# A change to a kernel

A Trainium2 kernel in raw Bass. Each change is traced through the code before it is run; then its result is given, and at the end why.

## The inputs

From the reference program:

~~~python
D_MODEL = 2048
BATCH = 1
SEQ = 256
DEPTH = 2
GRID_W = 64
CTX_LEN = 256
ROPE_THETA = 10000.0
Q_BLOCK = 128
LN_EPS = 1e-6
RMS_EPS = 1e-6
A_HEADS = 8
A_Q_LORA = 768
A_KV_LORA = 512
A_NOPE = 128
A_ROPE = 64
A_V = 128
A_SCALE = (A_NOPE + A_ROPE) ** -0.5
B_HEADS = 8
B_KV_HEADS = 2
B_GROUP = B_HEADS // B_KV_HEADS
B_HEAD_DIM = 128
B_SCALE = B_HEAD_DIM ** -0.5
A_WIDTH = A_HEADS * A_V
B_WIDTH = B_HEADS * B_HEAD_DIM
ATTN_WIDTH = A_WIDTH + B_WIDTH
ATTN_IN = A_Q_LORA + A_KV_LORA + A_ROPE + B_WIDTH + 2 * B_KV_HEADS * B_HEAD_DIM + ATTN_WIDTH
C_EXPAND = 2
C_WIDTH = C_EXPAND * D_MODEL
C_GROUPS = 16
C_GROUP_DIM = C_WIDTH // C_GROUPS
N_EVEN = (DEPTH + 1) // 2
N_ODD = DEPTH // 2
DEEPNORM_ALPHA = (2.0 * DEPTH) ** 0.25
DEEPNORM_BETA = (8.0 * DEPTH) ** -0.25
DEPTH_2 = 1
CHUNK = 64
D_MIX = D_MODEL
D_CONV = D_MIX // 2
D_SSM = D_MIX - D_CONV
CONV_WIDTH = 31
SSM_GROUP = 16
SSM_GROUPS = D_SSM // SSM_GROUP
SSM_STATE = 64
N_MEM = 256
MEM_HEADS = 4
EPS = 1e-6
def setup_inputs(seed=0):
    out = dict(first_inputs(seed))
    for name, value in second_inputs(seed + 1).items():
        if name != "x":
            out[name + "_2"] = value
    return out
def setup_inputs(seed=0):
    import zlib
    import numpy as np
    out = dict(_drawn_inputs(seed))
    spreads = {}
    factors = {'ctx': 7.685,
     'c_ctx': 4.068,
     'ada_b': 8.0,
     'ln_b': 3.04,
     'wq_b': 7.668,
     'q_lora_norm': 8.0,
     'kv_lora_norm': 8.0,
     'wkv_b': 3.464,
     'q_norm_b': 8.0,
     'k_norm_b': 8.0,
     'conv_ln_b_2': 4.048,
     'ssm_lam_re_2': 64.0,
     'norm_mem_g_2': 8.0,
     'mem_norm_g_2': 6.256,
     'norm_ffn_g_2': 8.0,
     'peer_w_q_2': 2.935,
     'peer_keys_2': 2.911,
     'peer_u_2': 3.246,
     'peer_v_2': 2.948}
    for name, (base, spread) in spreads.items():
        noise = np.random.default_rng([zlib.crc32(name.encode()), seed]).standard_normal(out[name].shape)
        drawn = base * np.exp(spread * noise) if base else spread * noise
        out[name] = __import__('jax').numpy.asarray(drawn.astype(out[name].dtype))
    for name, factor in factors.items():
        out[name] = (out[name] * factor).astype(out[name].dtype)
    return out
~~~

## The kernel

This version passes the check below. Parts that the changes do not touch are left out, as marked.

~~~python
from contextlib import ExitStack
import numpy as np
import concourse.bass as bass
from concourse import mybir
F32 = mybir.dt.float32
F32R = mybir.dt.float32r
U32 = mybir.dt.uint32
ACT = mybir.ActivationFunctionType
ALU = mybir.AluOpType
AX_X = mybir.AxisListType.X
P = 128
D = 2048
KD = D // P
SEQ = 256
# ... lines 15 to 17 left out
Q_LORA, KV_LORA, ROPE_A, HEADS, HD = 768, 512, 64, 8, 128
# ... lines 19 to 22 left out
D_CONV, TAPS = 1024, 31
NC = D_CONV // P
PAD = TAPS - 1
S_GROUPS, S_DIM, S_STATE = 64, 16, 64
S_TILES = S_GROUPS * S_STATE // P
S_BATCH = 4
# ... lines 29 to 34 left out
K1 = 1024
# ... lines 36 to 53 left out
    def after(self, *names):
        self.value += self.by
        for name in names:
            assert name not in self.c.moments, name
            self.c.moments[name] = (self.sem, self.value)
        return self.sem
class Program:
    def __init__(self, c, eng, name):
        self.c, self.eng, self.name, self.passed = c, eng, name, {}
        self.side, self.rate, self.owed = [], 1, 0.0
    def wait_ge(self, *moments):
        for m in moments:
            if m is None:
                continue
            if isinstance(m, Signal):
                sem, value = m.sem, m.value
            else:
                while m not in self.c.moments:
                    self.c.stuck[self.name] = m
                    yield None
                sem, value = self.c.moments[m]
            if self.passed.get(sem.name, 0) < value:
                self.eng.wait_ge(sem, value)
                self.passed[sem.name] = value
    def aside(self, n=None):
        if n is None:
            self.owed += self.rate
            n = int(self.owed)
            self.owed -= n
            if not n:
                return
        left = n or -1
        while self.side and left:
            for step in self.side[0]:
                if step:
                    left -= 1
                    break
                yield None
            else:
                self.side.pop(0)
class Banks:
    def __init__(self, banks):
        self.banks, self.holder, self.next = banks, [None] * len(banks), 0
# ... lines 97 to 99 left out
        self.tiles, self.rate = tiles, rate
# ... lines 101 to 103 left out
        self.last = len(self.blocks) * self.K - 1
# ... lines 105 to 108 left out
class Core:
    def __init__(self, nc, ctx, I, out):
        self.nc, self.ctx, self.I, self.out = nc, ctx, I, out
# ... lines 112 to 119 left out
        self.ring = self.sb("ring", [P, RING, SLOT])
# ... lines 121 to 131 left out
        self.aux = Banks([self.ps(f"aux{i}") for i in range(4)])
        self.bank = {}
        self.ring_in = [Signal(self, f"ring_in{i}", 16) for i in range(2 * RING)]
        self.pe_full = Signal(self, "pe_bank_full")
# ... lines 136 to 142 left out
        self.a_step = Signal(self, "act_step")
        self.g_step = Signal(self, "pool_step")
# ... lines 145 to 147 left out
        self.scratch = self.sb("scratch", [P, 3584])
# ... lines 149 to 164 left out
        self.E = self.scratch[:, 1536:2560].rearrange("p (e a x) -> p e a x", e=2, a=PH_TILES)
# ... lines 166 to 172 left out
        self.phases = nc.dram_tensor("phases", (S_TILES // S_BATCH, P, 2 * S_BATCH * SEQ), F32, kind="Internal").ap()
# ... lines 174 to 177 left out
    def at(self, first, *shape):
        n = 1
        for s in shape:
            n *= s
        assert first + n <= ARENA, (first, shape)
        ap = self.arena[:, first:first + n]
        if len(shape) == 2:
            return ap.rearrange("p (a b) -> p a b", a=shape[0])
        if len(shape) == 3:
            return ap.rearrange("p (a b c) -> p a b c", a=shape[0], b=shape[1])
        return ap
# ... lines 189 to 193 left out
    def slot(self, load, *shape):
        n = 1
        for s in shape:
            n *= s
        ap = self.flat[:, self.unit_of[load] * UNIT:self.unit_of[load] * UNIT + n]
        return ap.rearrange("p (a b) -> p a b", a=shape[0]) if len(shape) == 2 else ap
# ... lines 200 to 215 left out
def sp_slot(c, load, units=2, at=None):
# ... lines 217 to 233 left out
        program.rate = L.rate
def sp_weights(c, L):
    if L.rate is not None:
        c.sp.rate = L.rate * L.kc / L.every
# ... lines 238 to 247 left out
def pe_bank(c, banks, key):
    i = banks.next
    banks.next = (i + 1) % len(banks.banks)
    if banks.holder[i] is not None:
        yield from c.pe.wait_ge(("free", banks.holder[i]))
    banks.holder[i] = key
    c.bank[key] = banks.banks[i]
    return banks.banks[i]
def pe_rows(c, L, lhs, tiles):
    pe = c.pe
    for n, w in L.blocks:
        banks = {}
# ... lines 260 to 270 left out
                names += [("used", load)] if t == tiles[-1] else []
# ... lines 272 to 274 left out
def pe_cols(c, L, rhs, ready=lambda ch: ()):
    pe = c.pe
    for n, w in L.blocks:
        banks = {}
        for j in range(0, w // P, 2):
            banks[j] = yield from pe_bank(c, c.lin, (L.name, n, j))
        for ch in L.chunks:
# ... lines 282 to 284 left out
            for j in range(w // P):
                o = banks[j - j % 2][:, (j % 2) * SEQ:(j % 2 + 1) * SEQ]
                for k in range(L.kc):
                    mm = c.nc.tensor.matmul(o, wt[:, k, j * P:(j + 1) * P], rhs(ch + k),
                                            start=(ch + k == 0 and j % 2 == 0), stop=(ch + k == L.K - 1),
                                            skip_group_check=True)
# ... lines 291 to 297 left out
    c.nc.vector.tensor_copy(dst, src()).then_inc(c.v_out.after(("free", key)), 1)
# ... lines 299 to 301 left out
def rows_free(L, tiles, n0=None):
    return [("free", (L.name, n, t)) for n, _ in L.blocks for t in tiles]
# ... lines 304 to 308 left out
    load = (L.name, n, k - k % L.kc)
# ... lines 310 to 320 left out
    load = (L.name, n, k - k % L.kc)
# ... lines 322 to 337 left out
def pe_split_rows(c, L, x_names, lhs, x_turn=None, at={}, sums=1):
    pe = c.pe
    begin(pe, L)
    part = L.K // sums
    for n, w in L.blocks:
        for k in range(L.K):
            if k % part == 0:
                banks, keys = [], [(L.name, n, t) + ((0,) if k + part < L.K else ()) for t in range(L.tiles)]
# ... lines 346 to 363 left out
                names += [("used", ("parts", L.name))] if t == L.tiles - 1 and i == L.last else []
# ... lines 365 to 370 left out
def pe_split_cols(c, L, x_name, rhs, x_turn=None, before=None, at={}):
    pe = c.pe
    begin(pe, L)
    for n, w in L.blocks:
        if before is not None:
            yield from before(L.blocks.index((n, w)))
        banks = []
# ... lines 378 to 380 left out
        for k in range(L.K):
# ... lines 382 to 390 left out
            for j in range(w // P):
                o = banks[j // 2][:, (j % 2) * SEQ:(j % 2 + 1) * SEQ]
                b = slice(j * P, (j + 1) * P)
                c.nc.tensor.matmul(o, hi[:, b], rhs(0, k), start=(k == 0 and j % 2 == 0), stop=False,
                                   skip_group_check=True)
                c.nc.tensor.matmul(o, hi[:, b], rhs(1, k), start=False, stop=False, skip_group_check=True)
                mm = c.nc.tensor.matmul(o, lo[:, b], rhs(0, k), start=False, stop=(k == L.K - 1),
                                        skip_group_check=True)
# ... lines 399 to 407 left out
class Job:
    def __init__(self, L, out, x_part=None, side=(), end=None, at={}):
        self.L, self.out, self.x_part, self.side, self.end, self.at = L, out, x_part, side, end, at
# ... lines 411 to 420 left out
        L = job.L
# ... lines 422 to 436 left out
def a_jobs(c, jobs):
    yield from split(c, c.a, a_high_of_weights, jobs)
def v_split(c, L, x_part, out):
    yield from v_jobs(c, [Job(L, out, x_part)])
def a_split(c, L, x_part, out):
    yield from a_jobs(c, [Job(L, out, x_part)])
# ... lines 443 to 446 left out
    for load in c.parts_after:
# ... lines 448 to 454 left out
    for key, ks in turn_banks(name, nk, nt):
        yield from c.pe.wait_ge(*(ready(ks[0]) if callable(ready) else ready))
        bank = yield from pe_bank(c, c.aux, key)
# ... lines 458 to 464 left out
def turned(c, key, a, nt, f=P):
    return c.bank[key][0:f, a * nt * P:(a + 1) * nt * P]
def v_turn_out(c, name, dst, nk, nt, gain=None, shift=None, f=P):
    for b, (key, ks) in enumerate(turn_banks(name, nk, nt)):
# ... lines 469 to 481 left out
    for b, (key, ks) in enumerate(turn_banks(name, nk, nt)):
# ... lines 483 to 496 left out
def v_rstd(c, name, dst, src, mul, tmp, free=()):
    v, x, s = c.v, tmp[0], tmp[1]
    vt, step = c.nc.vector.tensor_tensor, c.v_step
# ... lines 500 to 552 left out
    c.moments[(name, "squares")] = (c.a_step.sem, c.a_step.value)
def v_rms(c, name, squares, tiles=range(NT)):
    t0, t1 = tiles[0], tiles[-1] + 1
# ... lines 556 to 577 left out
        key = ("spread", name, b)
        yield from c.v.wait_ge(("full", key))
        c.nc.vector.tensor_copy(dst[:, b * 512:(b + 1) * 512], c.bank[key][:, :]).then_inc(c.v_out.after(("free", key)), 1)
# ... lines 581 to 584 left out
        key = ("spread", name, b)
        bank = yield from pe_bank(c, c.aux, key)
# ... lines 587 to 592 left out
def idle(n):
    return (True for _ in range(n))
def steps(n, program):
    taken = 0
    for step in program:
# ... lines 598 to 628 left out
    key, j = ("mod", layer, n), n // P
# ... lines 630 to 641 left out
        key = ("mod", layer, n)
        bank = yield from pe_bank(c, c.aux, key)
# ... lines 644 to 652 left out
def a_phases(c):
    a, act, step = c.a, c.nc.scalar.activation, c.a_step
    dt, x, th, cs, sn, t0, t1, t2 = ph_views(c)
# ... lines 656 to 660 left out
    act(t1, th, ACT.Sin, scale=0.5).then_inc(step.after(("ph", "sin")), 1)
def v_phases(c):
    v, step, vt, vs = c.v, c.v_step, c.nc.vector.tensor_tensor, c.nc.vector.tensor_scalar
    dt, x, th, cs, sn, t0, t1, t2 = ph_views(c)
# ... lines 665 to 678 left out
    for part in (p1, p2, p3):
# ... lines 680 to 703 left out
def g_phases(c):
    g, step, pt, copy = c.g, c.g_step, c.nc.gpsimd.tensor_tensor, c.nc.gpsimd.tensor_copy
    dt, x, th, cs, sn, t0, t1, t2 = ph_views(c)
    E, tmp = c.E, c.E_tmp
# ... lines 708 to 710 left out
    for b in range(S_TILES // PH_TILES):
# ... lines 712 to 721 left out
        while n < SEQ:
# ... lines 723 to 733 left out
            C = cn.unsqueeze(2).broadcast_to([P, PH_TILES, n])
# ... lines 735 to 784 left out
    X, steps = c.mem_in, beside_memory()
# ... lines 786 to 804 left out
    nc, v, X, steps = c.nc, c.v, c.mem_in, beside_memory()
# ... lines 806 to 828 left out
    key, j, n = ("mod0", b), b * MOD_WIDTH // P, MOD_WIDTH // P
# ... lines 830 to 838 left out
    name, X = INPUTS[w], c.mem_in
# ... lines 840 to 848 left out
    name, X = INPUTS[w], c.mem_in
# ... lines 850 to 859 left out
    nc, a, X = c.nc, c.a, c.mem_in
# ... lines 861 to 886 left out
    sp.side = [sp_beside(c)]
# ... lines 888 to 890 left out
    sp.owed = 0.0
# ... lines 892 to 896 left out
    pe, X = c.pe, c.mem_in
# ... lines 898 to 902 left out
    pe.side, pe.owed = [pe_beside(c)], 0.0
# ... lines 904 to 908 left out
def v_mem(c):
    v, X = c.v, c.mem_in
# ... lines 911 to 914 left out
    v.side, v.owed = [v_beside(c)], 0.0
# ... lines 916 to 925 left out
    def x_part(q):
# ... lines 927 to 931 left out
    a, nc, X = c.a, c.nc, c.mem_in
# ... lines 933 to 943 left out
    a.side, a.owed = [a_beside(c)], 0.0
# ... lines 945 to 995 left out
        self.squares, self.rope_tmp = c.at(24 * K1, 1024), c.at(25 * K1, 2048)
# ... lines 997 to 1040 left out
    sp, X = c.sp, c.attn
    sp.owed = 0.0
    for L in X.lins:
# ... lines 1044 to 1057 left out
    nc, pe, X = c.nc, c.pe, c.attn
    pe.owed = 0.0
# ... lines 1060 to 1103 left out
        key = ("ka", 2 * g + h)
        bank = yield from pe_bank(c, c.lin, key)
# ... lines 1106 to 1111 left out
        key = ("va", g, t)
        bank = yield from pe_bank(c, c.lin, key)
# ... lines 1114 to 1122 left out
        key = ("scores", h, t)
        bank = yield from pe_bank(c, c.lin, key)
# ... lines 1125 to 1134 left out
        key = ("probT", h, t)
        bank = yield from pe_bank(c, c.aux, key)
# ... lines 1137 to 1142 left out
    key = ("mix", h)
    bank = yield from pe_bank(c, c.aux, key)
# ... lines 1145 to 1150 left out
        mm = c.nc.tensor.matmul(bank[:, 0:SEQ], v, X.probT(n)[:, k, :], start=(k == 0), stop=(k == 3))
    mm.then_inc(c.pe_full.after(("full", key)), 1)
def v_rope(c, x, cos, sin, heads, half, tmp, apart=False):
    vt, step = c.nc.vector.tensor_tensor, c.v_step
    xe = x.rearrange("p h (f two) -> p h f two", two=2)
    x1, x2 = xe[:, :, :, 0], xe[:, :, :, 1]
    C = cos.unsqueeze(1).broadcast_to([P, heads, half])
    S = sin.unsqueeze(1).broadcast_to([P, heads, half])
# ... lines 1159 to 1172 left out
def v_q_norms(c):
    nc, v, X, step = c.nc, c.v, c.attn, c.v_step
    yield True
    yield from v.wait_ge(("q_lora", "squares"), ("normed", "ctx", 1, D - 512))
# ... lines 1177 to 1193 left out
def v_kv_norms(c):
    nc, v, X, step = c.nc, c.v, c.attn, c.v_step
    yield True
    yield from v.wait_ge(("kv_lora", "squares"))
# ... lines 1198 to 1221 left out
def v_head_squares(c, x, heads, at, apart=False):
# ... lines 1223 to 1233 left out
def v_head_norm(c, x, heads, g, at, apart=False):
    step = c.v_step
    r = c.ss[:, 1, at:at + heads]
    c.nc.vector.tensor_tensor(x, x, r.unsqueeze(2).broadcast_to([P, heads, HD]), ALU.mult).then_inc(step.after(), 1)
# ... lines 1238 to 1240 left out
    c.nc.vector.tensor_tensor(x, x, c.qn[:, g, :].unsqueeze(1).broadcast_to([P, heads, HD]), ALU.mult).then_inc(step.after(), 1)
    yield from c.v.wait_ge(step)
def v_rows_tiles(c, L, dst, tiles, ready=()):
# ... lines 1244 to 1250 left out
def a_rows_tiles(c, L, dst, tiles, ready=()):
# ... lines 1252 to 1260 left out
    nc, v, X, step = c.nc, c.v, c.attn, c.v_step
    def z_out(L, ready=()):
# ... lines 1263 to 1269 left out
    v.owed = 0.0
    yield from v_jobs(c, [
        Job(X.z_q, z_out(X.z_q, MEM_STORED)), Job(X.z_qb, z_out(X.z_qb)),
        Job(X.z_kv, z_out(X.z_kv), side=[steps(Q_STEPS, v_q_norms(c))]), Job(X.z_kvb, z_out(X.z_kvb)),
        Job(X.gate0, nothing, side=[steps(KV_STEPS, v_kv_norms(c))], end=turns), Job(X.gate1, nothing),
# ... lines 1275 to 1318 left out
    key = ("probT", head(n), 0)
# ... lines 1320 to 1323 left out
    key = ("mix", head(n))
# ... lines 1325 to 1331 left out
        key = ("scores", h, t)
# ... lines 1333 to 1347 left out
def a_q_norms(c):
    a, nc, X = c.a, c.nc, c.attn
# ... lines 1350 to 1352 left out
    c.moments[("q_lora", "squares")] = (c.a_step.sem, c.a_step.value)
# ... lines 1354 to 1358 left out
def a_kv_norms(c):
    a, nc, X = c.a, c.nc, c.attn
# ... lines 1361 to 1363 left out
    c.moments[("kv_lora", "squares")] = (c.a_step.sem, c.a_step.value)
# ... lines 1365 to 1369 left out
def a_squares_of(c, x, junk, total):
    yield from c.a.wait_ge(c.a_step)
    c.nc.scalar.activation(junk, x, ACT.Square, accum_out=total).then_inc(c.a_step.after(), 1)
def a_attention(c):
    nc, a, X, step = c.nc, c.a, c.attn, c.a_step
# ... lines 1375 to 1377 left out
    def z_out(L, ready=()):
# ... lines 1379 to 1386 left out
    a.owed = 0.0
    yield from a_jobs(c, [
        Job(X.z_q, z_out(X.z_q, MEM_STORED)), Job(X.z_qb, z_out(X.z_qb)),
        Job(X.z_kv, z_out(X.z_kv), side=[steps(Q_STEPS, a_q_norms(c))]), Job(X.z_kvb, z_out(X.z_kvb)),
# ... lines 1391 to 1422 left out
def a_turned_probs(c, X, n):
    key = ("probT", head(n), 1)
    yield from c.a.wait_ge(("full", ("mix", head(n - 2))) if n > 1 else None, ("attn", "q_roped") if n else None,
                           ("full", key))
    c.nc.scalar.copy(X.probT(n)[:, :, P:2 * P], c.bank[key][:, :].rearrange("p (k q) -> p k q", k=4)).then_inc(
# ... lines 1428 to 1440 left out
        key = ("scores", h, t)
# ... lines 1442 to 1445 left out
    def __init__(self, c, L, name, yT, hi, lo, products=None):
        self.L, self.name, self.yT, self.hi, self.lo, self.products = L, name, yT, hi, lo, products
    def lhs(self, a, k, t):
        return (self.hi, self.lo)[a][:, k * SEQ + t * P:k * SEQ + (t + 1) * P]
def v_residual_parts(c, R):
    def x_part(q):
        yield from v_low_of_x(c, R.name, q, R.yT, R.hi, R.lo)
    return x_part
def a_residual_parts(c, R):
    def x_part(q):
# ... lines 1456 to 1459 left out
    nc, v, L = c.nc, c.v, R.L
# ... lines 1461 to 1476 left out
    load = ("gb", layer)
# ... lines 1478 to 1481 left out
def v_post_norm(c, layer, H):
    nc, v, step, load = c.nc, c.v, c.v_step, ("gb", layer)
# ... lines 1484 to 1486 left out
    for t in range(NT):
        nc.vector.scalar_tensor_tensor(out=H[:, t, :], in0=H[:, t, :], scalar=c.mv[:, t, 0:1], in1=gb[:, 0:D],
                                       op0=ALU.subtract, op1=ALU.mult).then_inc(step.after(), 1)
# ... lines 1490 to 1497 left out
        self.L = Lin("w_out_attn", c.I["w_out_attn"][0], 0, D)
# ... lines 1499 to 1576 left out
def v_part_turn(c, name, x, hi, lo, gain=None, shift=None):
    def part(q):
# ... lines 1579 to 1583 left out
def a_part_turn(c, name, x, hi, gain=None, shift=None):
    def part(q):
# ... lines 1586 to 1591 left out
def pe_transform(c, X):
    yield from c.pe.wait_ge(("dft", "in"))
    for b in range(KD // 2):
# ... lines 1595 to 1601 left out
        mm.then_inc(c.pe_full.after(("full", key)), 1)
# ... lines 1603 to 1628 left out
def v_transform_low(c, X, q):
# ... lines 1630 to 1632 left out
    c.nc.vector.tensor_tensor(X.low_part(q), halves(F), halves(hi), ALU.subtract).then_inc(
        c.v_low.after(("low", "f_F", q)), 1)
def a_transform(c, X):
    yield from idle(4)
    for q in range(4):
        yield from c.a.wait_ge(("f_shifted", q))
        c.nc.scalar.copy(X.F_hi[:, q * 1024:(q + 1) * 1024], X.F[:, q % 2, :]).then_inc(
            c.a_high.after(("high", "f_F", q)), 1)
        yield from idle(2)
def pe_channels(c, X, b):
    nc = c.nc
    for g in (2 * b, 2 * b + 1):
# ... lines 1645 to 1656 left out
        mm.then_inc(c.pe_full.after(("full", key)), 1)
def a_channels(c, X, g):
    key = ("dft", g)
    yield from c.a.wait_ge(("full", key), ("f_sums", g - 2) if g > 1 else None)
    c.nc.scalar.copy(X.odd[:, g % 2, :], c.bank[key][:, 2 * SIDE + 4:3 * SIDE + 4]).then_inc(c.a_step.after(("f_odd", g)), 1)
# ... lines 1662 to 1717 left out
def v_fourier(c):
    v, X = c.v, c.fourier
    yield from v_layer_norm(c, "f_x", lambda t: X.H[:, t, :], lambda t: X.xn[:, t, :])
    x_part = v_part_turn(c, "f_x", X.hT, X.hr[0], X.hr[1], gain=lambda k: c.mod[:, 1, 16 + k, 0:1],
                         shift=lambda k: c.mod[:, 1, k, 0:1])
    low, last = v_residual_parts(c, X.R), len(X.u_lin.blocks) - 1
    v.side, v.owed = [v_transform(c, X), v_row_modulation(c, GATE_BLOCKS)], 0.0
    def spread():
        yield from v.wait_ge(("used", ("parts", X.u_lin.name)))
# ... lines 1727 to 1738 left out
def a_fourier(c):
# ... lines 1740 to 1743 left out
    x_part = a_part_turn(c, "f_x", X.hT, X.hr[0], gain=lambda k: c.mod[:, 1, 16 + k, 0:1],
                         shift=lambda k: c.mod[:, 1, k, 0:1])
    silu = a_cols_act(c, X.g_lin, lambda j: X.yT[:, j:j + 2, :], ACT.Silu)
    part, last = a_residual_parts(c, X.R), len(X.u_lin.blocks) - 1
# ... lines 1748 to 1768 left out
class Mixer:
    def __init__(self, c):
# ... lines 1771 to 1775 left out
        self.uT = c.at(4 * K1, NC, SEQ)
        self.cpad = c.at(6 * K1, NC, SEQ + PAD)
        self.convT = c.at(9 * K1, NC, SEQ)
        self.ysT = c.at(11 * K1, NC, SEQ)
        self.hn = c.at(17 * K1, NT, D)
        self.x = c.at(21 * K1, KD * SEQ)
        self.hi = c.at_r(13 * K1, KD * SEQ)
# ... lines 1783 to 1790 stand in the diff
        self.zT = c.at(13 * K1, NC, SEQ)
        self.z_flat = c.at(13 * K1, NC * SEQ)
        self.zs = c.at(15 * K1, NC, SEQ)
        self.zr = [c.at_r(17 * K1, NC * SEQ), c.at_r(19 * K1, NC * SEQ)]
        self.cen = c.at(21 * K1, NC, SEQ)
        self.tmp = c.at(23 * K1, NC, SEQ)
        self.tmp2 = c.at(21 * K1, NC, SEQ)
# ... lines 1798 to 1804 left out
    def y_cols(self, a, k, t):
        part = self.y_hi[:, k * SEQ:(k + 1) * SEQ] if a == 0 else self.y_lo[k // NC][:, k % NC * SEQ:(k % NC + 1) * SEQ]
        return part[:, t * P:(t + 1) * P]
# ... lines 1808 to 1810 left out
        if a == 0:
            return self.hi[:, k * SEQ:(k + 1) * SEQ]
        return self.lo[k // 8][:, k % 8 * SEQ:(k % 8 + 1) * SEQ]
    def z_cols(self, a, k):
# ... lines 1815 to 1821 stand in the diff
def tap_at(s, tap):
    return ((s * TAP_CHUNKS + tap // TAP_CHUNK) % TAP_SLOTS) * TAP_CHUNK + tap % TAP_CHUNK
def sp_phases(c, k):
    yield from sp_load(c, ("phases", k), c.phases[k], 2 * S_BATCH, SEQ, units=1, at=4 - k % 2)
def sp_mixer(c):
    X = c.mixer
    L = X.lin
    loads = [(n, w, ch) for n, w in L.blocks for ch in L.chunks]
    for n, (b, w, ch) in enumerate(loads):
        if n == 8:
            c.units, c.unit_next = 3, 0
# ... lines 1833 to 1842 stand in the diff
    c.units, c.unit_next = 2 * RING - 2, 4
    yield from sp_weights(c, X.L)
def pe_column_sums(c, key, x):
    bank = yield from pe_bank(c, c.aux, key)
# ... lines 1847 to 1891 stand in the diff
    yield from pe_states_out(c, X, NC - 1)
def pe_conv(c, X, s):
    pe, banks = c.pe, []
    for i in range(CONV_SET):
        bank = yield from pe_bank(c, c.lin, ("conv", s, i))
        banks.append(bank)
    yield from pe.wait_ge(("cpad", 2 * s), ("cpad", 2 * s + 1))
    for tap in range(TAPS):
        yield from pe.wait_ge(("tap", s, tap // TAP_CHUNK))
        for k in range(CONV_SET):
            for i in range(CONV_SET):
                r, o = slice(32 * i, 32 * i + 32), 32 * ((i + k) % CONV_SET)
                mm = c.nc.tensor.matmul(banks[i][o:o + 32, 0:SEQ], X.taps[r, tap_at(s, tap), k, :],
                                        X.cpad[r, CONV_SET * s + k, tap:tap + SEQ], start=(tap == 0), stop=(tap == TAPS - 1))
        names = [("tap_used", s, tap // TAP_CHUNK)] if tap % TAP_CHUNK == TAP_CHUNK - 1 or tap == TAPS - 1 else []
# ... lines 1907 to 1913 stand in the diff
    yield from g.wait_ge(("tap_used", n // TAP_CHUNKS, n % TAP_CHUNKS) if n >= 0 else None)
    at = tap_at(s, first)
    cols = c.col("conv_w").rearrange("p (k t) -> p t k", t=TAPS)[:, first:first + w, CONV_SET * s:CONV_SET * (s + 1)]
    for k in range(CONV_SET):
# ... lines 1918 to 1929 stand in the diff
    def begin(b):
        if b == 2:
            pe.side, pe.rate, pe.owed = [pe_ssm(c, X)], SSM_RATE, 0
        return nothing()
    yield from pe_split_cols(c, X.lin, "mix_x", X.cols, turn, begin)
    for s in range(2):
        yield from pe_conv(c, X, s)
    yield from pe.aside(0)
# ... lines 1938 to 1947 left out
def pe_row_sums(c, name, x):
# ... lines 1949 to 1955 left out
    mm.then_inc(c.pe_full.after(("full", key)), 1)
def over_columns(row):
    return row.unsqueeze(1).broadcast_to([P, NC, SEQ])
def v_state_weights(c, X):
# ... lines 1960 to 1962 left out
    C, CK, x = X.C, X.CK, X.CK_tmp
    yield from c.v.wait_ge(("s5_c", "in"))
    vt(CK[:, 0], C[:, 0], kr, ALU.mult).then_inc(step.after(), 1)
# ... lines 1966 to 1968 left out
    vt(CK[:, 1], C[:, 0], ki, ALU.mult).then_inc(step.after(), 1)
# ... lines 1970 to 1973 left out
    vt(CK[:, 0], CK[:, 0], x[:, 0], ALU.subtract).then_inc(step.after(), 1)
    yield True
    vt(CK[:, 1], CK[:, 1], x[:, 1], ALU.add).then_inc(step.after(), 1)
    yield True
    yield from c.v.wait_ge(step)
    c.nc.vector.tensor_scalar(CK[:, 1], CK[:, 1], -1.0, None, ALU.mult).then_inc(step.after("CK"), 1)
# ... lines 1980 to 2025 stand in the diff
    key = ("ys", k)
    yield from c.v.wait_ge(("full", key))
    c.nc.vector.scalar_tensor_tensor(out=X.ysT[:, k, :], in0=X.uT[:, k, :], scalar=c.col("ssm_d", k),
                                     in1=c.bank[key][:, 0:SEQ], op0=ALU.mult, op1=ALU.add).then_inc(
        c.v_out.after(("free", key)), 1)
def v_conv_norm(c, X):
    vt, step, key = c.nc.vector.tensor_tensor, c.v_step, ("sum", "conv_mean")
    yield from c.v.wait_ge(("full", key))
    vt(X.cen, X.convT, over_columns(c.bank[key][:, 0:SEQ]), ALU.subtract).then_inc(step.after("centred", ("free", key)), 1)
# ... lines 2035 to 2039 left out
def v_mixer(c):
# ... lines 2041 to 2044 left out
    def x_part(q):
# ... lines 2046 to 2048 left out
        yield from v.wait_ge(("high", "mix_x", q))
        nc.vector.tensor_tensor(X.lo_part(q), X.x[:, s], X.hi[:, s].bitcast(F32), ALU.subtract).then_inc(
# ... lines 2051 to 2079 left out
    def low(q):
        g = GROUP_NORMS[q // 2][1]
        yield from v.wait_ge(("high", "y_mix", q))
        for k in range(4 * q, 4 * q + 4):
            s, r = slice(k * SEQ, (k + 1) * SEQ), slice(k % NC * SEQ, (k % NC + 1) * SEQ)
            nc.vector.scalar_tensor_tensor(out=X.y_lo[k // NC][:, r], in0=X.y[:, s], scalar=c.col(g, k % NC),
                                           in1=X.y_hi[:, s].bitcast(F32), op0=ALU.mult, op1=ALU.subtract).then_inc(
# ... lines 2087 to 2105 left out
    yield from v_jobs(c, [
        Job(X.glu_lin, nothing, z_part, at={NC - 1: conv_low}, end=gated),
        Job(X.L, lambda b: add(b, 1), at={1: first(lambda: low(2)), 3: first(lambda: low(3)), 9: lambda b: add(b, 0)})])
def v_column_rstd(c, X, name):
    key = ("sum", name)
    yield from c.v.wait_ge(("full", key))
    yield from v_rstd(c, name, X.stat[:, 1, :], c.bank[key][:, 0:SEQ], 1.0, (X.stat[:, 2, :], X.stat[:, 3, :]),
                      [("free", key)])
def a_mixer(c):
# ... lines 2115 to 2120 stand in the diff
    yield from a_row_squares(c, "mix_x", lambda t: X.H[:, t, :])
    yield from a_rstd(c, "mix_x", st_tmp(c, NT))
    yield from a_rms_rows(c, "mix_x", lambda t: X.H[:, t, :], lambda t: X.hn[:, t, :])
    x_part = a_part_turn(c, "mix_x", X.x, X.hi, gain=lambda k: c.col("mix_g", k))
    def out(b):
        n, w = L.blocks[b]
        if b < 2:
            yield from a_copy_out(c, (L.name, n, 2), X.uT[:, 4 * b + 2:4 * b + 4, :], lambda: pairs(c.bank[(L.name, n, 2)][:, :]))
        elif b % 2 == 0:
            j = 4 * (b // 2 - 1) + 2
            yield from a.wait_ge("state_weights_read")
            yield from a_copy_out(c, (L.name, n, 2), X.cpad[:, j:j + 2, PAD:], lambda: pairs(c.bank[(L.name, n, 2)][:, :]))
        else:
            for i in range(2):
# ... lines 2135 to 2147 stand in the diff
    def z_part(q):
        a_high_of_x(c, "z", q, X.z_flat, X.zr[0])
        return nothing()
    def glu_out(b):
        yield from a_cols_act(c, X.glu_lin, lambda j: X.zs[:, j:j + 2, :], ACT.Sigmoid)(b)
# ... lines 2153 to 2158 left out
    def high(q):
        g = GROUP_NORMS[q // 2][1]
        yield from a.wait_ge("conv_silu" if q < 2 else "gated")
        for k in range(4 * q, 4 * q + 4):
            s = slice(k * SEQ, (k + 1) * SEQ)
            nc.scalar.activation(X.y_hi[:, s], X.y[:, s], ACT.Copy, scale=c.col(g, k % NC)).then_inc(
# ... lines 2165 to 2176 left out
    a.side, a.rate, a.owed = [a_conv_norm(c, X)], 0.5, 0
    yield from a_jobs(c, [
        Job(X.glu_lin, glu_out, z_part, at={
            3: second(lambda: conv_silu(0)), 4: second(lambda: conv_silu(2)), 5: second(lambda: conv_silu(4)),
            6: second(lambda: conv_silu(6)), 7: second(conv_high)}),
        Job(X.L, a_block_squares(c, X.L, X.H), at={
            0: first(lambda: high(2)), 2: first(lambda: high(3)),
# ... lines 2184 to 2189 stand in the diff
    yield True
    yield from a_rstd(c, "conv_ln", (X.stat[:, 2, :], X.stat[:, 3, :]))
    yield True
def v_added_product(c, R, H, before=nothing):
    def x_part(q):
# ... lines 2195 to 2206 left out
def a_added_product(c, R, H, ready, before=nothing):
    yield from c.a.wait_ge(*ready)
    def x_part(q):
# ... lines 2210 to 2212 left out
    c.moments[(R.name, "squares")] = (c.a_step.sem, c.a_step.value)
# ... lines 2214 to 2241 left out
def g_memory(c):
    g, X = c.g, c.memory
    values, keys = Signal(c, "mem_values_back", 16), Signal(c, "mem_keys_back", 16)
    yield from g.wait_ge(*MEM_STORED, ("low", "mem_x", 3))
    c.nc.gpsimd.dma_start(X.KT, c.memk).then_inc(keys.after(("keys", "back")), 16)
    c.nc.gpsimd.dma_start(X.VV, c.memv).then_inc(values.after(("values", "back")), 16)
def pe_memory(c):
    nc, pe, X, KH = c.nc, c.pe, c.memory, c.memory.KH
    turn = pe_part_turn(c, "mem_x", lambda t: X.hn[:, t, :], normed("mem_x"))
    def scores(h):
# ... lines 2252 to 2258 left out
        mm.then_inc(c.pe_full.after(("full", key)), 1)
    def turn_probs(h):
# ... lines 2261 to 2267 left out
        mm.then_inc(c.pe_full.after(("full", key)), 1)
    def mix(h):
        yield from pe.wait_ge(("free", ("mem_probT", h)), ("values", "back"))
        for j in range(0, KH, 2):
# ... lines 2272 to 2278 left out
            mm.then_inc(c.pe_full.after(("full", key)), 1)
# ... lines 2280 to 2282 left out
def v_memory(c):
# ... lines 2284 to 2286 left out
    x_part = v_part_turn(c, "mem_x", X.x, X.hr[0], X.hr[1], gain=lambda k: c.col("mem_g", k))
# ... lines 2288 to 2321 left out
def a_memory(c):
# ... lines 2323 to 2325 left out
    x_part = a_part_turn(c, "mem_x", X.x, X.hr[0], gain=lambda k: c.col("mem_g", k))
# ... lines 2327 to 2335 left out
    def mixed_out(h):
        key = ("mem_out", h, 0)
        yield from a.wait_ge(("full", key))
        nc.scalar.copy(X.oT[:, h * KH:h * KH + 2, :], pairs(c.bank[key][:, :])).then_inc(c.a_out.after(("free", key)), 1)
# ... lines 2340 to 2347 left out
    c.moments[(X.R.name, "squares")] = (c.a_step.sem, c.a_step.value)
# ... lines 2349 to 2415 left out
def sp_experts(c):
# ... lines 2417 to 2421 left out
    yield from sp.wait_ge(("used", last_load(X.q_lins[-1])))
# ... lines 2423 to 2430 left out
def pe_choose(c, X, t, h0, n=HH):
    yield from c.pe.wait_ge(("keys", "in"), *[("free", ("query", h)) for h in range(h0, h0 + n) if h < HH or h % HH == 0])
    for sd in range(2):
# ... lines 2434 to 2439 left out
        mm.then_inc(c.pe_full.after(("full", key)), 1)
def pe_queries(c, X, h0, n):
    pe, L = c.pe, X.q_lins[h0 // HH]
    bank = yield from pe_bank(c, c.lin, ("query", h0))
    for ch in L.chunks:
# ... lines 2445 to 2454 left out
        if names:
            mm.then_inc(c.pe_full.after(*names), 1)
def pe_experts(c):
# ... lines 2458 to 2468 left out
    for n, (t, table, k) in enumerate(ORDER):
# ... lines 2470 to 2479 left out
        if on_pe(k):
# ... lines 2481 to 2486 left out
            mm.then_inc(c.pe_full.after(("row_used", t, 1, k), *names), 1)
# ... lines 2488 to 2515 left out
def v_choose(c, X, t, h0, n=HH):
# ... lines 2517 to 2533 left out
    vt(X.cand[:, 0:n], v1[:, hs, 0, :].unsqueeze(3).broadcast_to([P, n, TOPK, TOPK]),
       v1[:, hs, 1, :].unsqueeze(2).broadcast_to([P, n, TOPK, TOPK]), ALU.add).then_inc(step.after(), 1)
# ... lines 2536 to 2545 left out
    for f, sd, e in ((X.pif, 0, X.e1), (X.pjf, 1, X.e2)):
        for h in range(n):
            vt(X.eq[:, h], by_head(f)[:, h0 + h, :].unsqueeze(2).broadcast_to([P, TOPK, TOPK]), iota, ALU.is_equal).then_inc(
                step.after(), 1)
        yield from v.wait_ge(step)
        vt(X.eq[:, 0:n], X.eq[:, 0:n], i1f[:, hs, sd, :].unsqueeze(2).broadcast_to([P, n, TOPK, TOPK]), ALU.mult).then_inc(
# ... lines 2552 to 2561 left out
    gt, th = X.g[:, t, ks].rearrange("p (h k) -> p h k", h=n), tv[:, hs, :]
    vt(gt, th, th[:, :, 0:1].broadcast_to([P, n, TOPK]), ALU.subtract).then_inc(step.after(("logits", t, h0)), 1)
    yield from v.wait_ge(("exps", t, h0))
    nc.vector.tensor_reduce(X.hsum[:, hs], gt, AX_X, ALU.add).then_inc(step.after(), 1)
# ... lines 2566 to 2568 left out
    vt(gt, gt, X.hsum[:, hs].unsqueeze(2).broadcast_to([P, n, TOPK]), ALU.mult).then_inc(step.after(), 1)
    yield from v.wait_ge(step)
def a_choose(c, X, t, h0, n=HH):
    ks = slice(h0 * TOPK, (h0 + n) * TOPK)
    yield from c.a.wait_ge(("logits", t, h0))
    c.nc.scalar.activation(X.g[:, t, ks], X.g[:, t, ks], ACT.Exp).then_inc(c.a_step.after(("exps", t, h0)), 1)
# ... lines 2575 to 2635 left out
def a_experts(c):
# ... lines 2637 to 2649 left out
    for n, (t, table, k) in enumerate(ORDER):
# ... lines 2651 to 2669 left out
        if k == E_SLOTS - 1:
# ... lines 2671 to 2673 left out
            c.moments[(("out", t), "squares")] = (c.a_step.sem, c.a_step.value)
# ... lines 2675 to 2677 left out
def g_experts(c):
    g, X = c.g, c.experts
    got = [Signal(c, f"gather{i}", 16) for i in range(len(X.bufs))]
    yield from g.wait_ge(("used", last_load(c.memory.L)), ("used", ("parts", c.memory.L.name)),
# ... lines 2682 to 2744 left out
def kernel(**inputs):
# ... lines 2746 to 2756 left out
    aa, ab = angles(ROPE_A), angles(HD)
# ... lines 2758 to 2760 left out
    tile, part = _np.arange(8)[:, None], _np.arange(P)[None, :]
# ... lines 2762 to 2816 left out
~~~

## The check

Each version is built for the chip and then run in the instruction-level simulator with its race detector on. The run must end, and the outputs must be finite and agree with the reference within bounds. A version can fail by a data race, a semaphore race, a deadlock, NaN or inf, wrong values, a read of memory that it has not written, or a refusal by the build. The simulator fills memory that was never written with NaN and refuses most reads of bytes that still belong to an earlier tile.

## Change 1, to the kernel above

~~~diff
--- before.py
+++ after.py
@@ -1783,8 +1783,8 @@
         self.lo = [c.at_r(9 * K1, KD * SEQ // 2), c.at_r(27 * K1, KD * SEQ // 2)]
         self.sg = c.at(29 * K1, 2, 512)
         self.ab = [[c.at((17 + 2 * par + i) * K1, S_BATCH, SEQ) for i in range(2)] for par in range(2)]
-        self.t1, self.t2 = c.at(21 * K1, S_BATCH, SEQ), c.at(22 * K1, S_BATCH, SEQ)
-        self.pre = c.at(23 * K1, 4, 512)
+        self.scans = [[c.at((21 + 2 * par + i) * K1, S_BATCH, SEQ) for i in range(2)] for par in range(2)]
+        self.by_cos, self.by_sin = (c.scratch[:, n:n + 1024].rearrange("p (q e t) -> p q e t", q=2, e=2) for n in (1536, 2560))
         self.CK = c.at(25 * K1, 2, S_TILES, 32)
         self.C = c.at(6 * K1, 2, S_TILES, 32)
         self.CK_tmp = c.at(11 * K1, 2, S_TILES, 32)
@@ -1815,7 +1815,8 @@
         return self.zr[a][:, k * SEQ:(k + 1) * SEQ]
 PHASES_IN = ("phase", S_TILES // PH_TILES - 1)
 GROUP_NORMS = (("conv_rms", "grp_conv"), ("ssm_rms", "grp_ssm"))
-SSM_RATE = 0.3
+SSM_RATE, SSM_STEPS = 0.5, 9
+PHASES_AT = {11: 1, 17: 2, 21: 3}
 CONV_SET = 4
 TAP_CHUNK, TAP_SLOTS = 4, 3
 TAP_CHUNKS = -(-TAPS // TAP_CHUNK)
@@ -1833,10 +1834,10 @@
             yield from sp_load(c, "s5_b", c.I["s5_b"].rearrange("(k p) n -> p k n", p=P), 8, 256, units=1, at=5)
             yield from c.sp.wait_ge(PHASES_IN)
             yield from sp_phases(c, 0)
-        if n == 14:
-            yield from sp_phases(c, 1)
+        if n in PHASES_AT:
+            yield from sp_phases(c, PHASES_AT[n])
         yield from sp_load(c, (L.name, b, ch), L.src(b, w, ch), L.kc, w, units=1)
-    for k in range(2, NC):
+    for k in range(max(PHASES_AT.values()) + 1, NC):
         yield from sp_phases(c, k)
     c.units, c.unit_next = 4, 0
     yield from sp_weights(c, X.glu_lin)
@@ -1847,45 +1848,44 @@
     for k in range(NC):
         mm = c.nc.tensor.matmul(bank[:, 0:SEQ], c.mean[:, :], x[:, k, :], start=(k == 0), stop=(k == NC - 1))
     mm.then_inc(c.pe_full.after(("full", key)), 1)
-def pe_state_inputs(c, X, k, jj):
-    key = ("bu", k, jj)
-    bank = yield from pe_bank(c, c.aux, key)
-    tabs, r = c.slot("s5_b", 8, 256), slice(32 * jj, 32 * jj + 32)
+def pe_state_inputs(c, X, k, j0):
+    banks = []
+    for jj in (j0, j0 + 1):
+        bank = yield from pe_bank(c, c.aux, ("bu", k, jj))
+        banks.append(bank)
+    tabs = c.slot("s5_b", 8, 256)
     for part in range(2):
-        mm = c.nc.tensor.matmul(bank[:, part * SEQ:(part + 1) * SEQ], tabs[r, k, part * P:(part + 1) * P],
-                                X.uT[r, k, :], start=True, stop=True, skip_group_check=True)
-    names = [("used", "s5_b")] if k == NC - 1 and jj == S_BATCH - 1 else []
-    mm.then_inc(c.pe_full.after(("full", key), *names), 1)
+        for jj in (j0, j0 + 1):
+            r = slice(32 * jj, 32 * jj + 32)
+            mm = c.nc.tensor.matmul(banks[jj - j0][:, part * SEQ:(part + 1) * SEQ], tabs[r, k, part * P:(part + 1) * P],
+                                    X.uT[r, k, :], start=True, stop=True, skip_group_check=True)
+    names = [("used", "s5_b")] if k == NC - 1 and j0 == S_BATCH - 2 else []
+    mm.then_inc(c.pe_full.after(("full", ("bu", k, j0)), *names), 1)
 def pe_states_out(c, X, k):
     key = ("ys", k)
     bank = yield from pe_bank(c, c.aux, key)
-    yield from c.pe.wait_ge("CK", ("states", k))
-    re, im = X.ab[k % 2]
-    for jj in range(S_BATCH):
-        j = k * S_BATCH + jj
-        out = bank[32 * jj:32 * jj + 32, 0:SEQ]
-        c.nc.tensor.matmul(out, X.CK[:, 0, j, :], re[:, jj, :], start=True, stop=False)
-        mm = c.nc.tensor.matmul(out, X.CK[:, 1, j, :], im[:, jj, :], start=False, stop=True)
+    yield from c.pe.wait_ge("CK", ("states", k, 0), ("states", k, 1))
+    (re_cos, im_sin), (re_sin, im_cos) = X.ab[k % 2], X.scans[k % 2]
+    for n, (x, part) in enumerate(((re_cos, 0), (im_sin, 0), (re_sin, 1), (im_cos, 1))):
+        for jj in range(S_BATCH):
+            mm = c.nc.tensor.matmul(bank[32 * jj:32 * jj + 32, 0:SEQ], X.CK[:, part, k * S_BATCH + jj, :], x[:, jj, :],
+                                    start=(n == 0), stop=(n == 3), skip_group_check=True)
     mm.then_inc(c.pe_full.after(("full", key)), 1)
 def pe_ssm(c, X):
     yield from c.pe.wait_ge(("in", "s5_b"), *[("free", (X.lin.name, n, j)) for n, _ in X.lin.blocks[:2] for j in (0, 2)])
     yield from pe_state_inputs(c, X, 0, 0)
-    yield from pe_state_inputs(c, X, 0, 1)
     for k in range(NC):
+        yield True
+        yield from pe_state_inputs(c, X, k, 2)
+        yield True
+        yield True
+        yield True
         if k:
             yield from pe_states_out(c, X, k - 1)
         yield True
-        yield from pe_state_inputs(c, X, k, 2)
-        yield True
-        yield from pe_state_inputs(c, X, k, 3)
-        yield True
-        yield True
-        yield True
         if k + 1 < NC:
             yield from pe_state_inputs(c, X, k + 1, 0)
         yield True
-        if k + 1 < NC:
-            yield from pe_state_inputs(c, X, k + 1, 1)
         yield True
         yield True
         yield True
@@ -1907,7 +1907,8 @@
         names += [("full", ("conv", s))] if tap == TAPS - 1 else []
         if names:
             mm.then_inc(c.pe_full.after(*names), 1)
-        yield from pe.aside(1)
+        if tap % 2:
+            yield from pe.aside(1)
 def g_taps(c, X, s, chunk):
     g, n = c.g, s * TAP_CHUNKS + chunk - TAP_SLOTS
     first, w = chunk * TAP_CHUNK, min(TAP_CHUNK, TAPS - chunk * TAP_CHUNK)
@@ -1918,12 +1919,41 @@
         ins = c.nc.gpsimd.tensor_tensor(X.taps[:, at:at + w, k, :], c.ident32[:, :].unsqueeze(1).broadcast_to([P, w, 32]),
                                         cols[:, :, k].unsqueeze(2).broadcast_to([P, w, 32]), ALU.mult)
     ins.then_inc(c.g_step.after(("tap", s, chunk)), 1)
+def g_ssm(c, X):
+    g, gt, step = c.g, c.nc.gpsimd.tensor_tensor, c.g_step
+    for k in range(NC):
+        load, (t1, t2) = ("phases", k), X.scans[k % 2]
+        yield from g.wait_ge(("in", load))
+        E = c.slot(load, 2 * S_BATCH, SEQ)
+        for jj in range(S_BATCH):
+            x = X.by_sin[:, jj % 2]
+            yield from g.wait_ge(("bu_copied", k, jj))
+            gt(x, x, E[:, S_BATCH + jj, :].unsqueeze(1).broadcast_to([P, 2, SEQ]), ALU.mult).then_inc(
+                step.after(("by_sin", k, jj)), 1)
+            yield True
+        yield from idle(3)
+        last = k == NC - 1
+        if not last:
+            yield from g.wait_ge(("re_cos", k))
+            gt(t1, t1, E[:, S_BATCH:, :], ALU.mult).then_inc(step.after(), 1)
+        yield True
+        yield from g.wait_ge(("im_sin", k))
+        gt(t2, t2, E[:, 0:S_BATCH, :], ALU.mult).then_inc(
+            step.after(("states", k, 1), *([] if last else [("used", load)])), 1)
+        yield True
 def g_mixer(c):
-    X = c.mixer
-    yield from c.g.wait_ge(PHASES_IN, ("H", "post", 1), ("mix_x", "squares"))
+    g, X = c.g, c.mixer
+    yield from g.wait_ge(PHASES_IN, ("H", "post", 1), ("mix_x", "squares"))
+    for chunk in range(TAP_SLOTS):
+        yield from g_taps(c, X, 0, chunk)
+    g.side = [g_ssm(c, X)]
+    yield from g.aside(int(SSM_RATE * 4 * KD))
     for s in range(2):
         for chunk in range(TAP_CHUNKS):
-            yield from g_taps(c, X, s, chunk)
+            if s or chunk >= TAP_SLOTS:
+                yield from g_taps(c, X, s, chunk)
+            yield from g.aside(TAP_CHUNK // 2)
+    yield from g.aside(0)
 def pe_mixer(c):
     pe, X = c.pe, c.mixer
     turn = pe_part_turn(c, "mix_x", lambda t: X.hn[:, t, :], normed("mix_x"))
@@ -1980,46 +2010,44 @@
     yield True
 def v_ssm(c, X):
     nc, v, vt, step = c.nc, c.v, c.nc.vector.tensor_tensor, c.v_step
-    t1, t2 = X.t1, X.t2
+    def re_im(k, jj):
+        re, im = X.ab[k % 2]
+        tc, ts = X.by_cos[:, jj % 2], X.by_sin[:, jj % 2]
+        yield from v.wait_ge(("by_sin", k, jj), ("by_cos", k, jj))
+        vt(re[:, jj, :], tc[:, 0, :], ts[:, 1, :], ALU.add).then_inc(step.after(), 1)
+        vt(im[:, jj, :], tc[:, 1, :], ts[:, 0, :], ALU.subtract).then_inc(step.after(("re_im", k, jj)), 1)
     for k in range(NC):
-        a, b = X.ab[k % 2]
-        load = ("phases", k)
+        (re, im), (t1, t2), load = X.ab[k % 2], X.scans[k % 2], ("phases", k)
         for jj in range(S_BATCH):
             key = ("bu", k, jj)
-            yield from v.wait_ge(("full", key), ("in", load), ("full", ("ys", k - 2)) if k > 1 else None)
+            yield from v.wait_ge(("bu_copied", k, jj), ("in", load), ("full", ("ys", k - 2)) if k > 1 else None,
+                                 ("re_im", k, jj - 2) if jj > 1 else None)
             E = c.slot(load, 2 * S_BATCH, SEQ)
-            bank = c.bank[key][:, :].rearrange("p (a b) -> p a b", a=2)
-            q = 2 * (jj % 2)
-            tc = X.pre[:, q, :].rearrange("p (a b) -> p a b", a=2)
-            ts = X.pre[:, q + 1, :].rearrange("p (a b) -> p a b", a=2)
-            vt(tc, bank, E[:, jj, :].unsqueeze(1).broadcast_to([P, 2, SEQ]), ALU.mult).then_inc(step.after(), 1)
-            vt(ts, bank, E[:, S_BATCH + jj, :].unsqueeze(1).broadcast_to([P, 2, SEQ]), ALU.mult).then_inc(
-                step.after(("free", key)), 1)
-            yield from v.wait_ge(step)
-            vt(a[:, jj, :], tc[:, 0, :], ts[:, 1, :], ALU.add).then_inc(step.after(), 1)
-            vt(b[:, jj, :], tc[:, 1, :], ts[:, 0, :], ALU.subtract).then_inc(step.after(), 1)
-            if jj == 2 and k:
-                yield from v_states_out(c, X, k - 1)
+            vt(X.by_cos[:, jj % 2], c.bank[key][:, :].rearrange("p (e t) -> p e t", e=2),
+               E[:, jj, :].unsqueeze(1).broadcast_to([P, 2, SEQ]), ALU.mult).then_inc(
+                step.after(("free", key), ("by_cos", k, jj)), 1)
+            if jj:
+                yield from re_im(k, jj - 1)
             yield True
         cos, sin = E[:, 0:S_BATCH, :], E[:, S_BATCH:, :]
-        for x, t in ((a, t1), (b, t2)):
-            yield from v.wait_ge(step)
+        yield from re_im(k, S_BATCH - 1)
+        for x, t in ((re, t1), (im, t2)):
+            yield from v.wait_ge(("re_im", k, S_BATCH - 1))
             for jj in range(S_BATCH):
                 rho = c.rho[:, k * S_BATCH + jj:k * S_BATCH + jj + 1].broadcast_to([P, SEQ])
                 nc.vector.tensor_tensor_scan(t[:, jj, :], rho, x[:, jj, :], 0.0, ALU.mult, ALU.add).then_inc(step.after(), 1)
             yield True
+        if k:
+            yield from v_states_out(c, X, k - 1)
         yield from v.wait_ge(step)
-        vt(a, t1, cos, ALU.mult).then_inc(step.after(), 1)
-        vt(b, t2, sin, ALU.mult).then_inc(step.after(), 1)
-        yield True
-        yield from v.wait_ge(step)
-        vt(a, a, b, ALU.subtract).then_inc(step.after(), 1)
-        vt(t2, t2, cos, ALU.mult).then_inc(step.after(), 1)
-        yield True
-        yield from v.wait_ge(step)
-        vt(b, t1, sin, ALU.mult).then_inc(step.after(("used", load)), 1)
-        yield from v.wait_ge(step)
-        vt(b, b, t2, ALU.add).then_inc(step.after(("states", k)), 1)
+        vt(re, t1, cos, ALU.mult).then_inc(step.after(("re_cos", k)), 1)
+        yield True
+        nc.vector.scalar_tensor_tensor(out=im, in0=t2, scalar=-1.0, in1=sin, op0=ALU.mult, op1=ALU.mult).then_inc(
+            step.after(("im_sin", k), *([] if k == NC - 1 else [("states", k, 0)])), 1)
+        yield True
+        if k == NC - 1:
+            yield from v.wait_ge(("re_cos", k))
+            vt(t1, t1, sin, ALU.mult).then_inc(step.after(("states", k, 0), ("used", load)), 1)
         yield True
     yield from v_states_out(c, X, NC - 1)
 def v_states_out(c, X, k):
@@ -2115,6 +2143,7 @@
     nc, a, X, step = c.nc, c.a, c.mixer, c.a_step
     L = X.lin
     loaded = Signal(c, "s5_c_in", 16)
+    a.side, a.owed = [], 0.0
     yield from a.wait_ge(("H", "post", 1))
     nc.scalar.activation(c.mean[:, :], c.ones[:, :], ACT.Copy, scale=1.0 / D_CONV).then_inc(step.after("mean"), 1)
     nc.scalar.dma_start(X.C.rearrange("p a b h -> p (a b h)"), c.I["s5_c"]).then_inc(loaded.after(("s5_c", "in")), 16)
@@ -2135,13 +2164,19 @@
                 key = (L.name, n, 2 * i)
                 yield from a.wait_ge(("full", key), ("cpad", i) if b == 5 else None)
                 nc.scalar.activation(X.sg[:, i, :], c.bank[key][:, :], ACT.Sigmoid).then_inc(c.a_out.after(("free", key)), 1)
-    yield from a_split(c, L, x_part, out)
+        if b == 1:
+            a.side, a.rate, a.owed = [a_ssm(c, X)], SSM_RATE, 0.0
+    yield from a_jobs(c, [Job(L, out, x_part)])
     for s in range(2):
+        for tap in range(TAPS):
+            if tap % 2:
+                yield from a.aside(1)
         for i in range(CONV_SET):
             n, key = CONV_SET * s + i, ("conv", s, i)
             yield from a.wait_ge(("full", ("conv", s)))
             nc.scalar.activation(X.convT[:, n, :], c.bank[key][:, 0:SEQ], ACT.Identity, bias=c.col("conv_b", n)).then_inc(
                 c.a_out.after(("free", key)), 1)
+    yield from a.aside(0)
     yield from a.wait_ge(("free", ("ys", NC - 1)))
     nc.scalar.activation(X.zT, X.ysT, ACT.Gelu_apprx_tanh).then_inc(step.after("z"), 1)
     yield from a.wait_ge("z")
@@ -2184,6 +2219,15 @@
             3: first(lambda: squared("conv_rms", X.convT, X.tmp, "conv_silu")),
             7: first(lambda: squared("ssm_rms", X.ysT, X.tmp2, "gated")), 9: first(lambda: roots(0)), 15: first(lambda: roots(1))})])
     c.moments[("y_mix", "squares")] = (c.a_step.sem, c.a_step.value)
+def a_ssm(c, X):
+    for k in range(NC):
+        for jj in range(S_BATCH):
+            n = k * S_BATCH + jj - 2
+            yield from c.a.wait_ge(("full", ("bu", k, jj - jj % 2)), ("re_im", n // S_BATCH, n % S_BATCH) if n >= 0 else None)
+            c.nc.scalar.copy(X.by_sin[:, jj % 2].rearrange("p e t -> p (e t)"), c.bank[("bu", k, jj)][:, :]).then_inc(
+                c.a_step.after(("bu_copied", k, jj)), 1)
+            yield True
+        yield from idle(SSM_STEPS - S_BATCH)
 def a_conv_norm(c, X):
     yield from c.a.wait_ge("centred")
     c.nc.scalar.activation(X.tmp, X.cen, ACT.Square).then_inc(c.a_step.after(("squared", "conv_ln")), 1)
~~~

### Trace

1. The hunks in order.
 - Mixer buffers: `t1`, `t2`, `pre` (21K to 25K) become `scans`, four 1024-float regions at 21K to 24K. `by_cos`, `by_sin` are views of `c.scratch` at 1536:2560 and 2560:3584.
 - Constants: `SSM_RATE` 0.5, `SSM_STEPS` 9, `PHASES_AT`.
 - `sp_mixer`: phases 1, 2, 3 load at n = 11, 17, 21; 4 to 7 follow.
 - PE: `pe_state_inputs` takes two banks with one `full`; `pe_states_out` runs four products per jj, term outermost; `pe_ssm` and the `pe_conv` aside rate change.
 - Pool: new `g_ssm`, new `g_mixer` schedule.
 - `v_ssm` is rewritten; `a_mixer` and `a_ssm` gain the bank copy.

2. Arena against other users. `scans` covers 21K to 25K. `X.x` is at 21K with KD*SEQ = 4096 floats, so 21K to 25K: the same floats. `X.x` is read by the high and low splits of `mix_x`. Who orders the first `scans` write after them? The scan write for k = 0 is on Vector, after `("re_im",0,3)`, which follows `("full",("bu",0,0))`; `pe_ssm` waits for blocks 0 and 1 of `X.lin` to be freed, and those matmuls consumed all k of high and low parts. Vector's own low split was read by those matmuls, ACT's high likewise. The old `t1` and `pre` occupied the same floats, in the same order. Closed. `ab` at 17K to 21K overlaps `hn`, read by PE turns within block 0; it closes the same way.

3. Scratch. `[P, 3584]`, so 2560+1024 = 3584 fits. `c.E` is scratch 1536:2560, used by the phase programs on Pool; `E_tmp`'s line is left out. Could a phase read or write still be in flight? The first writer of `by_sin` is ACT's copy, behind `("full",("bu",0,0))`. The PE's bank depends on the blocks of `X.lin`, freed by ACT and Vector, and not on phases. Vector's first `by_cos` write waits `("in",("phases",0))`, which sp loads after `PHASES_IN`. That is the load of the `phases` table, stored after E was complete, so `by_cos` is after E's reads by the store. For `by_sin` at 2560:3584: `s5_b` and `PHASES_IN` sit in `if n == 8`, and `s5_b` is issued before the `PHASES_IN` wait, so `("in","s5_b")` does not carry phases. Yet loads past n = 8 are issued after `sp.wait_ge(PHASES_IN)`. Block 0 and 1 need their chunks; `KD` = 16 over `kc`. `PHASES_AT` goes to 21 with blocks: widths are 512 (out(b) handles 4 columns of 128), D_CONV*2 + D_SSM = 3072 gives 6 blocks, so loads number 6*16/kc. With kc = 4, 24 loads: blocks 0 and 1 are loads 0 to 7, precisely before n = 8. So that path does not carry `PHASES_IN` to PE's `bu`.

4. Does another line carry `PHASES_IN` or the scratch's other users? Scratch 0:1536 is also used by norms; those lines are left out. The mixer starts after `("H","post",1)`, two layers in, while the phases are computed "beside" the memory or attention stages by Pool, ACT and Vector: `a_phases`, `v_phases`, `g_phases` are listed before the memory input. `g_mixer` waits `PHASES_IN`, so phases are stored before the mixer's Pool work. The `act(t1, th, ACT.Sin...)` steps show the phase work early. The `phases` stores' end relative to ACT's first copy rests on left-out lines; the real span from phases to layer 1's post norm passes through engines whose waits are not printed. On the printed lines no overlap is shown.

5. ACT copy, trip k = 0. Program order: jj = 0 waits `("full",("bu",0,0))`, n = -2, copies bank to `by_sin[:,0]`. jj = 1 key `jj - jj%2` = 0, same moment, bank `("bu",0,1)`. The `full` increment is on the last matmul of part 1, jj = j0+1; matmuls complete in program order, so all four outputs are covered. jj = 2 waits `("re_im",0,0)`, the reader of `by_sin[:,0]`; that increment is on the `im` op, after the `re` op on Vector's in-order queue, and its moment value counts both. k = 1, jj = 0: n = 2, `("re_im",0,2)`. Closed.

6. Pool `by_sin` multiply waits `bu_copied`, increments `by_sin`. Vector's `re_im` waits `by_sin` and `by_cos`. Vector's `by_cos` for jj waits `("re_im",k,jj-2)`; for jj = 0 of k = 1 the slot's prior reader is `re_im(0,2)`, same queue and already waited for later `re_im(0,3)` before scans, which the code waits explicitly. Closed.

7. The bank: ACT's read and Vector's read of one PSUM bank. Vector's `by_cos` waits `bu_copied`, so they are serial, and the `free` on Vector follows ACT's read too. PE's `pe_bank` waits `free` of the former holder. In `pe_state_inputs` two row tiles (32*jj) write different banks, one each. Closed.

8. Row tiles in `pe_states_out`: lhs `CK` uses 128 rows, column tiles 32*jj, one bank, different quadrants. `start=(n==0)` clears only that quadrant. For each quadrant the order is start, add, add, stop. Terms: Re state = cos·re − sin·im; with `part` 0, `re_cos` + `im_sin` (negated by -1.0). Part 1 is CK[1], negated, on `re_sin` + `im_cos`. `(re_cos, im_sin) = X.ab`, `(re_sin, im_cos) = X.scans`: t1*sin, t2*cos. Matches the Pool writes `E[S_BATCH:]` on t1 and `E[0:S_BATCH]` on t2. Old order: b = t1 sin + t2 cos. Same algebra.

9. In-place hazards. Pool writes t1 after `("re_cos",k)`, t2 after `("im_sin",k)`, both Vector's readers. On k = 7 Vector writes t1; `re_cos` waited, and `("states",7,0)` follows in the same in-order increment chain, covering im_sin. Pool's t2 gives `("states",7,1)`. For k < 7 `states k 1` on the last Pool op has a cumulative semaphore including t1. `("used", load)` for k = 7 is only on Vector's op; its Pool cos read is not covered, but phase 7's slot could be reloaded by later weights: `("phases",7)` sits at slot 4 - 1 = 3, and `c.units, c.unit_next = 4, 0` for `glu_lin` then uses units 0 to 3. Does unit 3's reload wait only `("used",("phases",7))`? Pool's `gt(t2,t2,E[:,0:4])` waits `im_sin` on Vector, the same start as Vector's `t1*sin`, and nothing orders Pool's finish before `used`.

10. Who refills unit 3? `sp_slot` waits `used` of the slot's previous load; its lines are left out, but the name `used` is what these loads carry. `glu_lin` loads begin at unit 0; the fourth would land in unit 3, or units 2 to 3 with the default `units=2`. The DMA starts after Vector's `t1` product; Pool's read of `cos` (1024 elements per partition, two inputs, on the slower engine) is still possible. Is there another wait between? `sp_weights` for `glu_lin` has only `sp_slot`'s waits as far as printed. The slot's cos half is the first 1024 floats of the unit. The race detector would flag DMA write against Pool read unless some wait on Pool intervenes. 

11. Correction to step 9: at k = 7 the `used` tag is set on Vector for t1*sin with a Vector semaphore value; the Pool op bears only `("states",7,1)`, consumed by PE. Vector's `used` moments for `glu_lin` loads come after `pe_states_out(7)`, yet the first loads of `glu_lin` into units 0 to 3 precede any such moment. So no chain from Pool's k = 7 read to that load is printed.

12. Deadlock check. `pe_ssm` orders `bu(k,2)`, `ys(k-1)`, `bu(k+1,0)`; four aux banks. `bu(k+1,0)` wants banks held by older entries: sequence 0,0,2,2,ys... `ys(k-1)` takes a bank freed by `v_states_out(k-1)`, which Vector issues after scans of k; Vector needs only bu(k,·) first. `ys(0)` waits `states(0,·)`; bu(1,2) is before it. Acyclic.

13. Build legality: Pool operands are SBUF only; `scalar_tensor_tensor` reads SBUF; ACT copies PSUM to SBUF. `("states",7,0)` is assigned once; the conditional lists avoid a duplicate name. `used` is named once per load.

14. Weighing: the strongest finding is Pool's unprotected final read of phase 7's cos table against the `glu_lin` load into unit 3; the scratch span stays unresolved. The other rings close. The forecast is a data race.

Verdict before the run: it fails with a data race (chance of passing: 35 in 100).

### Result

The version failed with a data race.

~~~text
RaceCondition: Single-core race (core 0)
WRITE(ring) without proper synchronization with prior op READ(ring) which is Pool instruction #1541, but this WRITE is only synchronized with Pool instructions through #1540. The current op is SDMA packets on HWDGE queue of SP (qSPDynamicHW) engines 0,1,2,3,4,5,6,7,8,9,10,11,12,13,14,15 (#318 on engine 0).
Prior Instruction I-20844 :  PL TensorTensor wait:S[dve_step]>=593 out=[dt.float32@arena_set+24576:[[30720, 128], [1, 1024]]] in=[dt.float32@arena_set+24576:[[30720, 128], [1, 1024]], dt.float32@ring_set+6144:[[16384, 128], [1, 1024]]] op=AluOpType.mult  update:S[pool_step]++1
Current Instruction I-20849 :  SP DMACopy wait:S[dve_step]>=594 out=[dt.float32@ring_set+6144:[[16384, 128], [512, 4], [1, 512]]] in=[dt.float32@in_ssm_glu_w_2_set+524800:[[1024, 128], [131072, 4], [1, 512]]] queue=qSPDynamicHW mode=Copy oob_is_err=True cce_op=AluOpType.bypass single_packet=False ant_dge_precooked=True  update:S[ring_in3]+=16
~~~

## Trying a fix

Steps 9 to 11 found this. Pool #1541 is the final `t2` multiply, waiting 593 (`("im_sin", 7)`) and reading the cos half at ring float 6144. The `ssm_glu_w_2` load into the same floats waits only 594, Vector's `t1 * sin`. `("used", load)` must also cover Pool #1541; making Vector wait `("states", k, 1)` keeps one moment.

~~~diff
--- before.py
+++ after.py
@@ -2047,5 +2047,5 @@
         yield True
         if k == NC - 1:
-            yield from v.wait_ge(("re_cos", k))
+            yield from v.wait_ge(("re_cos", k), ("states", k, 1))
             vt(t1, t1, sin, ALU.mult).then_inc(step.after(("states", k, 0), ("used", load)), 1)
         yield True
~~~

Vector's last product now starts after Pool's last multiply, so the moment `("used", ("phases", 7))` covers both readers. Earlier trips already signal it from Pool behind `im_sin`. Pool needs only `im_sin`, issued before the new wait, and `ys` 7 already needs both products, so no cycle shows. A left-out Vector step interleaved at the yield, or the scratch span of step 4 and later reuses, could still hide a fault; a pass is likelier. Chance of passing: 77 in 100.

The patched version passed the check.

The run confirms that the reported race is gone and that no other fault shows; it was not run on a chip. The patch cures the fault: `("used", load)` on Vector now follows both readers of the table. It gives up the overlap of the last `t1 * sin` with Pool's last `t2 * cos`. Pool's multiply could instead carry the mark after waiting for `("states", 7, 0)`, at the same price.

## Why change 1 failed

The rule that decides the case: the refill of a loaded buffer has to be ordered after the last read of every engine that reads it, so where one mark releases the buffer, that mark has to cover all of those reads. By the Trainium skill's architecture page engines synchronize only through semaphores, so on a chip the DMA can overwrite the cosines during Pool's read (not run).

In the passing kernel `("used", load)` also sat on a Vector product, but every table read was on Vector and `yield from v.wait_ge(step)` stood before it.

The trace in hindsight. The forecast was right. Step 9 decided it, by listing which engine carries `("used", load)` at k = 7, and step 10 placed the refill in unit 3.

Step 12 is false: "`ys(k-1)` takes a bank freed by `v_states_out(k-1)`". Over four aux banks `ys(0)` takes the bank of `bu(1,0)` and `ys(1)` that of `bu(2,0)`, each freed by Vector's `by_cos` product. The order stays acyclic.

Steps 3 and 4 rested on left-out lines and left the scratch span open, and step 3 took kc = 4 unprinted. The patched version keeps those scratch accesses and passed, so the checker reports no race there. Step 10's refill wait was also an unprinted line, which the message confirms.

To carry over. When a change moves one of several reads of a loaded buffer to another engine, check on the first, middle and last trip that what the refill waits for covers every engine's last read, above all where the last trip assigns the work differently.
